# A change to a kernel

A Trainium2 kernel in Tile. Each change is traced through the code before it is run; then its result is given, and at the end why.

## The inputs

From the reference program:

~~~python
D_MODEL = 1024
BATCH = 1
SEQ = 512
DEPTH = 2
MLA_HEADS = 8
MLA_NOPE = 64
MLA_ROPE = 32
MLA_V = 64
Q_LORA = 384
KV_LORA = 256
MLA_WIDTH = MLA_HEADS * MLA_V
DIL_PAIRS = ((128, 1), (512, 4), (2048, 16))
DIL_GROUPS = 3
DIL_HEADS = 8
DIL_HD = 64
DIL_WIDTH = DIL_HEADS * DIL_HD
ROT_DIM = DIL_HD // 4
MIX_WIDTH = MLA_WIDTH + DIL_WIDTH
ROPE_THETA = 500000.0
Q_BLOCK = 128
EPS = 1e-6
IN_SPLITS = (Q_LORA, KV_LORA, MLA_ROPE, MLA_WIDTH, 3 * DIL_GROUPS * DIL_WIDTH, DIL_WIDTH)
IN_WIDTH = Q_LORA + KV_LORA + MLA_ROPE + MLA_WIDTH + 3 * DIL_GROUPS * DIL_WIDTH + DIL_WIDTH
GRID_W = 64
CTX_LEN = 256
N_Q_HEADS = 8
N_KV_HEADS = 2
HEAD_DIM = 64
Q_PER_KV = N_Q_HEADS // N_KV_HEADS
ATTN_WIDTH = N_Q_HEADS * HEAD_DIM
KV_WIDTH = N_KV_HEADS * HEAD_DIM
ROPE_THETA_2 = 10000.0
POOL_WINDOWS = (2, 4, 8, 16)
POOL_GROUP = 128
POOL_WIDTH = POOL_GROUP * len(POOL_WINDOWS)
SG_GROUPS = 4
SG_GROUP_WIDTH = 128
SG_CHUNK = 128
SG_WIDTH = SG_GROUPS * SG_GROUP_WIDTH
CONV_K = 3
def setup_inputs(seed=0):
    out = dict(first_inputs(seed))
    for name, value in second_inputs(seed + 1).items():
        if name != "x":
            out[name + "_2"] = value
    return out
def setup_inputs(seed=0):
    import zlib
    import numpy as np
    out = dict(_drawn_inputs(seed))
    spreads = {}
    factors = {'norm_g': 8.0,
     'q_norm_g': 8.0,
     'kv_norm_g': 8.0,
     'ctx_2': 5.451,
     'q_gain_2': 8.0,
     'k_gain_2': 8.0,
     'sg_gain_2': 4.651,
     'router_g_b_2': 20.897,
     'router_e_b_2': 22.484,
     'sg_b_2': 3.356}
    for name, (base, spread) in spreads.items():
        noise = np.random.default_rng([zlib.crc32(name.encode()), seed]).standard_normal(out[name].shape)
        drawn = base * np.exp(spread * noise) if base else spread * noise
        out[name] = __import__('jax').numpy.asarray(drawn.astype(out[name].dtype))
    for name, factor in factors.items():
        out[name] = (out[name] * factor).astype(out[name].dtype)
    return out
~~~

## The kernel

This version passes the check below. Parts that the changes do not touch are left out, as marked.

~~~python
from itertools import chain, islice, repeat, zip_longest
import ml_dtypes
import numpy as np
import concourse.bass as bass
import concourse.tile as tile
from concourse import mybir
F32 = mybir.dt.float32
F32R = mybir.dt.float32r
BF16 = mybir.dt.bfloat16
I32 = mybir.dt.int32
U32 = mybir.dt.uint32
AF = mybir.ActivationFunctionType
# ... lines 13 to 18 left out
P = 128
# ... lines 20 to 38 left out
def layout(inp):
# ... lines 40 to 46 left out
    for L in range(2):
        wk = _kp(w[L])
        wc.append(_cat([wk[:, :, 0:336], wk[:, :, 336:672]]))
        vs = []
        for half in range(2):
            for g in range(3):
                c0 = 1184 + ((g * 3 + 2) * 8 + 4 * half) * 64
                vs.append(wk[:, :, c0 : c0 + 256])
        wv.append(_cat(vs))
        qs = []
        for hp in range(4):
            for t, g in QK_ORDER:
                qs.append(wk[:, :, _dil_cols(g, t, hp)])
        wqk.append(_cat(qs))
        gs = []
        for c0 in (672, 5792):
            for hp in range(4):
                gs.append(wk[:, :, c0 + hp * P : c0 + (hp + 1) * P])
        wg.append(_cat(gs))
# ... lines 66 to 68 left out
        for half in range(2):
            cols = [h * 96 + 64 + half * 16 + j for h in range(8) for j in range(16)]
            ms.append(uq[:, :, cols])
        for half in range(2):
            cols = [h * 128 + 64 + d for h in range(4 * half, 4 * half + 4) for d in range(64)]
            ms.append(ukv[:, :, cols])
        for hp in range(4):
            cols = [h * 96 + d for h in (2 * hp, 2 * hp + 1) for d in range(64)]
            ms.append(uq[:, :, cols])
            cols = [h * 128 + d for h in (2 * hp, 2 * hp + 1) for d in range(64)]
            ms.append(ukv[:, :, cols])
        wm.append(_cat(ms))
        ok = _kp(f["w_out"][L])
        os_ = []
        for grp in range(4):
            for n in range(2):
                os_.append(ok[:, 2 * grp : 2 * grp + 2, n * 512 : (n + 1) * 512])
        wo.append(_cat(os_))
# ... lines 87 to 124 left out
    for key in ("even_w_out_2", "odd_w_out_2"):
        ok = _kp(f[key][0])
        mo.append(_cat([
# ... lines 128 to 137 left out
    for L in range(2):
        for e in range(16):
            gk, uk, dk = _kp(f["w_gate_2"][L, e]), _kp(f["w_up_2"][L, e]), _kp(f["w_down_2"][L, e])
            gu = np.concatenate([gk, uk], axis=2)
            me.append(_cat([gu, dk[:, :, 0:512], dk[:, :, 512:1024]]))
# ... lines 143 to 146 left out
def constants():
# ... lines 148 to 191 left out
    for w in (2, 4, 8, 16):
        ic.append(w / (np.clip(tt + w - w // 2, 0, S) - np.clip(tt - w // 2, 0, S)))
# ... lines 194 to 208 left out
class Phase:
# ... lines 210 to 219 left out
    def __exit__(self, *a):
# ... lines 221 to 223 left out
        for tags in self.groups:
            for tag in tags:
                k.of.pop(tag, None)
# ... lines 227 to 230 left out
class K:
    def __init__(self, tc, ins, sb, ps, dr):
        self.tc, self.nc, self.I, self.sb, self.ps, self.dr = tc, tc.nc, ins, sb, ps, dr
# ... lines 234 to 238 left out
        self.of = {}
# ... lines 240 to 246 left out
    def t(self, shape, tag, bufs, dt=F32):
        pool = self.sb if tag in ("wraw", "whi", "wlo", "cath", "catl") else self.two if tag == "big" else self.of.get(tag, self.pool)
        if TAGS is not None:
            n = int(np.prod(shape[1:])) * (2 if dt == BF16 else 4)
            key = (pool.name, tag)
            TAGS[key] = max(TAGS.get(key, 0), n * bufs)
        return pool.tile(shape, dt, tag=tag, bufs=bufs, name=self.nm(tag))
# ... lines 254 to 273 left out
    def bank(self, tag, dt=F32):
        bufs = {"mm": 3, "s": 2, "pt": 2, "av": 1}[tag]
        return self.ps.tile([P, 512], dt, tag=tag, bufs=bufs, name=self.nm("ps" + tag))
    def raw(self, src, off, n):
        raw = self.t([P, n], "wraw", 4)
        self.nc.sync.dma_start(raw, src[:, off : off + n])
        return raw
    def weights(self, src, off, n, gate=None, raw=None, sub=None, tag=None):
        nc = self.nc
        if raw is None:
            raw = self.raw(src, off, n)
        if gate is not None:
            m = gate.shape[-1]
            r3 = raw.rearrange("p (a b) -> p a b", b=m)
            nc.gpsimd.tensor_tensor(r3, r3, gate.unsqueeze(1).to_broadcast([P, n // m, m]), ALU.mult)
        hi = self.t([P, n], *(tag or ("whi", 3)), F32R)
        lo = self.t([P, n], *(tag or ("wlo", 3)), F32R)
        self.split_to(hi, lo, raw, sub)
        if self.extra is not None:
            for _ in range(self.rate):
                next(self.extra, None)
        return hi, lo
    def mm3(self, out, lhs, rhs, first, last):
        mm = self.nc.tensor.matmul
        mm(out, lhs[0], rhs[0], start=first, stop=False)
        mm(out, lhs[0], rhs[1], start=False, stop=False)
        mm(out, lhs[1], rhs[0], start=False, stop=last)
    def fm(self, w, nk, rhs):
        acc = self.bank("mm")
        for c in range(nk):
            wc = (w[0][:, c * P : (c + 1) * P], w[1][:, c * P : (c + 1) * P])
            self.mm3(acc, wc, rhs[c], c == 0, c == nk - 1)
        return acc
    def copy(self, out, in_):
        self.flip ^= 1
        if self.flip:
            self.nc.scalar.activation(out, in_, AF.Copy)
        else:
            self.nc.vector.tensor_copy(out, in_)
    def rsqrt(self, ss, n, eps=True):
        out = []
        run(self.rsqrt_steps(ss, n, out.append, eps))
# ... lines 316 to 339 left out
    def split_to(self, hi, lo, src, sub=None):
        self.nc.scalar.activation(hi, src, AF.Copy)
        (sub or self.nc.vector).tensor_tensor(lo, src, hi.bitcast(F32), ALU.subtract)
    def transpose_norm(self, xn, hT, i):
        run(self.norm_steps(xn, hT, i))
    def norm_steps(self, xn, hT, i):
        nc = self.nc
        for q in range(2):
            pt = self.bank("pt")
            for j in range(4):
                k = 4 * q + j
                nc.tensor.transpose(pt[:, j * P : (j + 1) * P], xn[:, k * P : (k + 1) * P], self.ident)
            src = pt.rearrange("p (k t) -> p k t", k=4)
            c0 = i * P
            ks = slice(4 * q, 4 * q + 4)
            self.split_to(hT[0][:, ks, c0 : c0 + P], hT[1][:, ks, c0 : c0 + P], src)
# ... lines 356 to 366 left out
def weave(units, fill):
    total, done, j = sum(c for c, _ in fill), 0.0, 0
    for u, unit in enumerate(units):
# ... lines 370 to 374 left out
def block1_layer(k, L, x, hT):
    nc, I, t, fm = k.nc, k.I, k.t, k.fm
# ... lines 377 to 384 left out
    def wc_weights(half):
        return [
            k.weights(I["wc"][L], half * 2688 + k0_ * 336, nk * 336, raw=raws[k0_ // 3] if half == 0 else None,
                      tag=("v4", 10) if half == 0 and k0_ < 6 else None, sub=nc.gpsimd if L and half == 0 else None)
            for k0_, nk in chunks
        ]
    def latents(half, i):
        acc = k.bank("mm")
        for c in range(8):
            w = wc[half][c // 3]
            o = (c % 3) * 336
            k.mm3(acc[:, 0:336], tok(c, slice(i * P, (i + 1) * P)),
                  (w[0][:, o : o + 336], w[1][:, o : o + 336]), c == 0, c == 7)
        dst = cts[i][:, half * 336 : (half + 1) * 336]
        if L and half == 0:
            nc.scalar.activation(dst, acc[:, 0:336], AF.Copy)
# ... lines 401 to 412 left out
    def normal(i, xn):
# ... lines 414 to 416 left out
        elif not L:
            wc.append(wc_weights(0))
    if L:
# ... lines 420 to 426 left out
        def turned(i):
            nc.scalar.activation(us[i], us[i], AF.Copy, scale=rss[i])
            return k.norm_steps(us[i], hT, i)
        with k.tc.manual_schedule(engines={ENG.PE, ENG.SP, ENG.Pool, ENG.Activation, ENG.DVE}):
# ... lines 431 to 448 left out
            wc.append(wc_weights(1))
# ... lines 450 to 457 left out
    def qk(hp):
        out = qks[hp] = {}
        tiles = []
        R = []
        def block(b):
            if b % 4 == 0:
                R.append(t([P, 512], "rope", 3))
            tt, g = QK_ORDER[b]
            acc = fm(k.weights(I["wqk"][L], (hp * 6 + b) * 1024, 1024), 8, hfm)
            if (tt, g) == (1, 0):
# ... lines 468 to 471 left out
                nc.scalar.activation(body, acc, AF.Copy)
            else:
                dst = body = t([P, 512], "qk", 10)
                nc.scalar.activation(
                    dst.rearrange("p (r l) -> p r l", r=4),
                    acc.rearrange("p (l r) -> p r l", r=4),
                    AF.Copy,
# ... lines 479 to 481 left out
            tiles.append(body)
# ... lines 483 to 485 left out
        def rope():
            dil_cs = t([P, 2, 512], "v4", 10)
            nc.sync.dma_start(dil_cs, I["dil_cs"])
            for j in range(2):
# ... lines 490 to 495 left out
                else:
                    for sl, perm in ((slice(0, 32), "p (r l) -> p r l"), (slice(32, 64), "p (r l) -> p l r")):
# ... lines 498 to 504 left out
    def vproj(half):
        vs = vss[half] = {}
        ws = {}
        def tile(g, i):
            if i == 0:
                base = (half * 3 + g) * 2048
                ws[g] = [k.weights(I["wv"][L], base + c * 1024, 1024) for c in range(2)]
                vs[g] = t([P, 4, 256], "v4", 10)
            acc = k.bank("mm")
            sl = slice(i, 512, 4) if g else slice(i * P, (i + 1) * P)
            for c in range(8):
                w, o = ws[g][c // 4], (c % 4) * 256
                k.mm3(acc[:, 0:256], tok(c, sl), (w[0][:, o : o + 256], w[1][:, o : o + 256]), c == 0, c == 7)
            if g:
                nc.scalar.activation(vs[g][:, i, :], acc[:, 0:256], AF.Copy, scale=0.5)
            else:
                for src, dst in ((0, 64), (64, 0)):
                    nc.scalar.activation(vs[g][dst : dst + 64, (i + (src > 0)) % 4, :], acc[src : src + 64, 0:256], AF.Copy, scale=0.5)
        return [(2.6, lambda g=g, i=i: tile(g, i)) for g in (1, 2, 0) for i in range(4)]
    def gate(which, hp):
        def step():
            acc = fm(k.weights(I["wg"][L], (which * 4 + hp) * 1024, 1024), 8, hfm)
# ... lines 527 to 530 left out
    def wout(grp, ws=None):
        ws = ws or []
        def halves(i):
            if not ws:
                ws.extend(k.weights(I["wo"][L], grp * 2048 + n * 1024, 1024) for n in range(2))
            cat = cats[grp]
            for n in range(2):
                acc = k.bank("mm")
                for b in range(2):
                    cs = slice(i * P, (i + 1) * P)
                    w = ws[n]
                    k.mm3(acc, (cat[0][:, b, cs], cat[1][:, b, cs]),
# ... lines 543 to 547 left out
    def proj(hp):
        w = []
        def query():
            w.append(k.weights(I["wm"][L], 1792 + hp * 640, 640, tag=None if hp else ("k0", 2)))
            qa = fm(w[0], 3, cT[0:3])
            for e in range(2):
                h = 2 * hp + e
                q = t([96, 512], "qk", 10)
                nc.scalar.activation(q[0:64, :], qa[e * 64 : e * 64 + 64, :], AF.Copy, scale=-MLA_SCALE)
# ... lines 557 to 559 left out
        def key():
            ka = fm((w[0][0][:, 384:640], w[0][1][:, 384:640]), 2, cT[3:5])
            for e in range(2):
# ... lines 563 to 565 left out
                mq[2 * hp + e].append(kt)
# ... lines 567 to 573 left out
    if len(wc) < 2:
        wc.append(wc_weights(1))
# ... lines 576 to 591 left out
    def latent(b):
        pt = k.bank("pt")
        for i in range(4):
            nc.tensor.transpose(pt[:, i * P : (i + 1) * P], cts[i][:, b * P : (b + 1) * P], ident)
        c_ = t([P, 2, 512], "v4", 10, F32R)
        nc.scalar.activation(c_[:, 0, :], pt, AF.Copy, scale=gs[:, b : b + 1])
        nc.vector.scalar_tensor_tensor(c_[:, 1, :], pt, gs[:, b : b + 1], c_[:, 0, :].bitcast(F32), op0=ALU.mult, op1=ALU.subtract)
        cT.append((c_[:, 0, :], c_[:, 1, :]))
# ... lines 600 to 616 left out
    pt = k.bank("pt")
    for i in range(4):
        nc.tensor.transpose(pt[0:32, i * P : (i + 1) * P], ko[:, i, :], ident)
    krT = t([32, 512], "krT", 1)
    k.copy(krT, pt[0:32, :])
    w1 = k.weights(I["wm"][L], 0, 768)
    w2 = k.weights(I["wm"][L], 768, 1024)
    qx = []
    for b in range(2):
        qx.append(fm((w1[0][:, b * 384 : (b + 1) * 384], w1[1][:, b * 384 : (b + 1) * 384]), 3, cT[0:3]))
# ... lines 627 to 637 left out
    for half in range(2):
        v = t([P, 4, 256], "v4", 10)
        for i in range(4):
            acc = k.bank("mm")
            for c in range(2):
                o = half * 512 + c * 256
                ct = cT[3 + c]
                k.mm3(acc[:, 0:256], (ct[0][:, i * P : (i + 1) * P], ct[1][:, i * P : (i + 1) * P]),
                      (w2[0][:, o : o + 256], w2[1][:, o : o + 256]), c == 0, c == 1)
            nc.scalar.activation(v[:, i, :], acc[:, 0:256], AF.Copy, scale=0.5)
        vm.append(v)
# ... lines 649 to 657 left out
    def scores(u):
# ... lines 659 to 662 left out
        rows = slice(e * 64, e * 64 + 64)
# ... lines 664 to 667 left out
        cs = slice(i * P, (i + 1) * P)
        if not dil:
            q, kt = mq[hh]
            nc.tensor.matmul(sp, q[:, cs], kt, start=True, stop=True)
# ... lines 672 to 674 left out
        else:
# ... lines 676 to 685 left out
            nc.tensor.matmul(sp[:, 256:384], q1[rows, cs], k1[rows, cs], start=True, stop=True)
            nc.tensor.matmul(sp[:, 384:512], q2[rows, cs], k2[rows, cs], start=True, stop=True)
# ... lines 688 to 691 left out
    def transposed(u):
        h, i = u // 4, u % 4
        hd = heads[h]
        pt = k.bank("pt")
        for j in range(4):
            nc.tensor.transpose(pt[:, j * P : (j + 1) * P], hd.pr[i][:, j * P : (j + 1) * P], ident)
# ... lines 698 to 701 left out
        k.copy(dst, pt.rearrange("p (j q) -> p j q", j=4))
    def values(h):
        dil, hh = h // 8, h % 8
        e, hp = hh % 2, hh // 2
        rows = slice(e * 64, e * 64 + 64)
# ... lines 707 to 732 left out
        if e == 1:
# ... lines 734 to 743 left out
            k.split_to(cat[0][:, hp % 2, :], cat[1][:, hp % 2, :], sg)
# ... lines 745 to 766 left out
    for w, fill in enumerate(fills):
# ... lines 768 to 770 left out
    if L:
        k.kvw = [k.weights(I["ew"], c * 1024, 1024) for c in range(2)]
    w3 = wout(3, [k.weights(I["wo"][L], 6144 + n * 1024, 1024, tag=("v4", 10) if n else None) for n in range(2)])
# ... lines 774 to 781 left out
def adaln(k, rows):
    nc, I, t = k.nc, k.I, k.t
# ... lines 784 to 792 left out
    for L in range(2):
# ... lines 794 to 802 left out
        for j in (*range(16, 48), *range(16)):
            if L == 0 and j == 0:
                sC = cond("c_ctx")
            w = t([P, D], "wraw", 4)
# ... lines 807 to 842 left out
def wout2(k, src, grp, cat, x, g1B):
    ws = [k.weights(src, (grp * 2 + n) * 1024, 1024, gate=g1B[:, n * 512 : (n + 1) * 512]) for n in range(2)]
    def tiles():
        for i in range(4):
            for n in range(2):
                acc = k.bank("mm")
                for b in range(2):
                    cs = slice(i * P, (i + 1) * P)
                    w = ws[n]
                    k.mm3(acc, (cat[0][:, b, cs], cat[1][:, b, cs]),
# ... lines 853 to 857 left out
def token_acc(k, ws, lhs, nk, acc=None, c0=None):
    acc = k.bank("mm") if acc is None else acc
    for c in range(nk) if c0 is None else range(c0, c0 + 4):
        w = ws[c // 4]
        o = (c % 4) * 256
        k.mm3(acc[:, 0:256], lhs(c), (w[0][:, o : o + 256], w[1][:, o : o + 256]), c == 0, c == nk - 1)
    return acc
def tokmajor(k, ws, lhs, nk, dst):
    k.copy(dst, token_acc(k, ws, lhs, nk)[:, 0:256])
def hparts(hT):
    fmv = [(hT[0][:, c, :], hT[1][:, c, :]) for c in range(8)]
    def tok(i):
        sl = slice(i * P, (i + 1) * P)
        return lambda c: (hT[0][:, c, sl], hT[1][:, c, sl])
    return fmv, tok
def ctx_steps(k):
    nc, I, t = k.nc, k.I, k.t
# ... lines 875 to 887 left out
    def project(i):
# ... lines 889 to 892 left out
        acc = token_acc(k, k.kvw, lambda c: (aT[i][0][:, c, :], aT[i][1][:, c, :]), 8)
        nc.scalar.activation(T[:, i, :], acc[:, 0:256], AF.Copy)
# ... lines 895 to 901 left out
    def scale():
        T, rs = Tc["t"], []
        yield from k.rsqrt_steps(Tc["ss"], 4, rs.append)
# ... lines 905 to 908 left out
    def keys():
        T = Tc["t"]
        pt = k.bank("pt")
        for i in range(2):
            nc.tensor.transpose(pt[:, i * P : (i + 1) * P], T[:, i, 0:128], k.ident)
        KcT = t([P, D], "v4", 10)[:, 0:256]
        nc.scalar.activation(KcT, pt[:, 0:256], AF.Copy)
# ... lines 916 to 918 left out
def twice(k, dst, src):
    for half in (slice(0, 64), slice(64, 128)):
        k.nc.scalar.activation(dst[0][half, :], src, AF.Copy)
        k.nc.vector.tensor_tensor(dst[1][half, :], src, dst[0][half, :].bitcast(F32), ALU.subtract)
def even_mixer(k, x, rows):
    nc, I, t = k.nc, k.I, k.t
# ... lines 925 to 949 left out
    def final(i):
        nc.scalar.activation(x[:, i, :], x[:, i, :], AF.Copy, scale=rss[i][:, 0:1])
# ... lines 952 to 968 left out
    def finish(h0, nh):
        hs = slice(h0 * 64, (h0 + nh) * 64)
        for i in range(4):
            sq = t([P, 768], "pr", 3)[:, 0 : nh * 64]
            nc.scalar.activation(sq, T[i][:, hs], AF.Square, scale=0.125)
            v.tensor_reduce(ss[:, h0 * 4 + i * nh : h0 * 4 + (i + 1) * nh], sq.rearrange("p (h d) -> p h d", d=64), AX.X, ALU.add)
            a3 = T[i][:, hs].rearrange("p (h d) -> p h d", d=64)
            nc.gpsimd.tensor_tensor(a3, a3, gB[:, h0 : h0 + nh, :], ALU.mult)
            a5 = T[i][:, hs].rearrange("p (h a b d) -> p h a b d", h=nh, a=2, b=2)
# ... lines 978 to 988 left out
        for i in range(4):
            a3 = T[i][:, hs].rearrange("p (h d) -> p h d", d=64)
            v.tensor_tensor(a3, a3, rs[:, i * nh : (i + 1) * nh].unsqueeze(2).to_broadcast([P, nh, 64]), ALU.mult)
    def normal(i):
        acc = k.bank("mm")
# ... lines 994 to 996 left out
        nc.scalar.activation(T[i][:, 0:128], acc[:, 0:128], AF.Copy)
        nc.scalar.activation(V[:, i, :], acc[:, 128:256], AF.Copy)
    project, scale, keys = k.ctx
    turned = lambda i: k.norm_steps(us[i], hT, i)
    with k.tc.manual_schedule(engines={ENG.PE, ENG.SP, ENG.Pool, ENG.Activation, ENG.DVE}):
# ... lines 1002 to 1025 left out
        ahead = [k.weights(I["ew"], 2048, 1024)]
# ... lines 1027 to 1031 left out
    def query_weights(n):
        ws = ahead + [k.weights(I["ew"], (2 + 2 * n + c) * 1024, 1024) for c in range(len(ahead), 2)]
        ahead.clear()
        return ws
    def query(n, ws):
        for i in range(4):
            tokmajor(k, ws, tok(i), 8, T[i][:, 128 + n * 256 : 128 + (n + 1) * 256])
    pooled, cats = {}, {}
    def pool_weights(b):
        return k.weights(I["ew"], (6 + b) * 1024, 1024)
    def pool_means(b, w=None):
        acc = k.fm(w or pool_weights(b), 8, hfm)
# ... lines 1044 to 1046 left out
        nc.scalar.activation(p[:, 64:576], acc, AF.Copy)
        w = 2 << b
        wp = t([P, 512], *k.v4)
        nc.scalar.activation(wp, acc, AF.Copy, scale=float(w))
# ... lines 1051 to 1062 left out
    def pool_mix(b):
# ... lines 1064 to 1069 left out
        nc.scalar.activation(hi, y, AF.Copy, scale=psc[:, b : b + 1])
        v.scalar_tensor_tensor(lo, y, psc[:, b : b + 1], hi.bitcast(F32), op0=ALU.mult, op1=ALU.subtract)
    def wout(grp):
        tiles = []
        def half(i):
            if i == 0:
                tiles.append(wout2(k, I["mo"][0], grp, cats[grp], x, g1B))
# ... lines 1077 to 1079 left out
    def queries(hp):
        ptq = k.bank("pt")
        for i in range(4):
            nc.tensor.transpose(ptq[:, i * P : (i + 1) * P], T[i][:, (hp + 1) * P : (hp + 2) * P], ident)
        for e in range(2):
            rows_ = slice(e * 64, e * 64 + 64)
            Q = Qs[(hp, e)] = t([P, 512], "Q", 4, F32R)
            nc.scalar.activation(Q[0:64, :], ptq[rows_, :], AF.Copy, scale=-0.125)
            v.scalar_tensor_tensor(Q[64:128, :], ptq[rows_, :], -0.125, Q[0:64, :].bitcast(F32), op0=ALU.mult, op1=ALU.subtract)
    def scores(u):
        hp, i, e = u // 8, u % 8 // 2, u % 2
        g, cs = hp // 2, slice(i * P, (i + 1) * P)
        sx, sc = k.bank("s"), k.bank("mm")
        for part in range(2):
            nc.tensor.matmul(sx, Qs[(hp, e)][:, cs], Kx[g][part], start=part == 0, stop=part == 1)
        for part in range(2):
            nc.tensor.matmul(sc[:, 0:256], Qs[(hp, e)][:, cs], Kc[g][part], start=part == 0, stop=part == 1)
# ... lines 1097 to 1107 left out
    def transposed(u):
        PT = PTs[u] = t([P, 6, P], "PT", 4)
        for nk, o in ((4, 0), (2, 4)):
            pt = k.bank("pt")
            for j in range(nk):
                nc.tensor.transpose(pt[:, j * P : (j + 1) * P], prs[u][:, (o + j) * P : (o + j + 1) * P], ident)
            k.copy(PT[:, o : o + nk, :], pt[:, 0 : nk * P].rearrange("p (j q) -> p j q", j=nk))
    def values(u):
        hp, i = u // 8, u % 8 // 2
        g, cs = hp // 2, slice(i * P, (i + 1) * P)
        if i == 0:
            k.av = k.bank("av")
        for kt in range(6):
            vv = V[:, kt, g * 64 : g * 64 + 64] if kt < 4 else ckv[:, kt * P - 256 + g * 64 : kt * P - 192 + g * 64]
            for e in range(2):
                nc.tensor.matmul(k.av[e * 64 : e * 64 + 64, cs], vv, PTs[u - 1 + e][:, kt, :], start=kt == 0, stop=kt == 5)
        if i == 3:
# ... lines 1125 to 1127 left out
            k.split_to(cat[0][:, hp % 2, :], cat[1][:, hp % 2, :], k.av)
# ... lines 1129 to 1136 left out
    ws = query_weights(1)
    finish(0, 6)
    query(1, ws)
# ... lines 1140 to 1146 left out
    ptx = k.bank("pt")
# ... lines 1148 to 1164 left out
    for w, fill in enumerate(fills):
# ... lines 1166 to 1168 left out
def odd_mixer(k, x, rows):
    nc, I, t = k.nc, k.I, k.t
# ... lines 1171 to 1184 left out
    for n in range(2):
        ws = k.ahead[2 * n : 2 * n + 2]
        if n:
            ws.append(k.weights(I["ow"], 3072, 1024))
        for i in range(4):
            tokmajor(k, ws, tok(i), 8, v[:, i, n * 256 : (n + 1) * 256])
# ... lines 1191 to 1200 left out
    def block(kind, b):
        return k.fm(k.weights(I["ow"], (4 + kind * 4 + b) * 1024, 1024), 8, hfm)
    def conv(b, cat):
        hx = t([P, 512], "qk", 8)
        nc.scalar.activation(hx, block(0, b), AF.Copy)
# ... lines 1206 to 1214 left out
        k.split_to(cat[0][:, b % 2, :], cat[1][:, b % 2, :], zc)
    def spatial(g, cat):
# ... lines 1217 to 1223 left out
        k.split_to(cat[0][:, g % 2, :], cat[1][:, g % 2, :], y)
# ... lines 1225 to 1247 left out
SMALL = ("iota", "tri", "info", "rw", "lg", "sm", "cmp", "rank", "G", "lgr", "gm", "ge", "gsum", "e2", "w1", "w2", "sec", "We", "Ws",
         "Ab", "pos", "pos16", "most", "over", "oh", "row", "spread", "ix", "ws", "vinf", "vpos", "ivx", "ivw",
         "rs_v2", "rs_y2", "rs_h2", "rs_u2")
def moe(k, L, x, rows, out):
    nc, I, t, tc = k.nc, k.I, k.t, k.tc
# ... lines 1253 to 1274 left out
    def turned(i):
        src = ys[i]
        tT = tTs[i] = xgs[i].rearrange("p (c t) -> p c t", c=8)
        for q in range(2):
            pt = k.bank("pt")
            for j in range(4):
                nc.tensor.transpose(pt[:, j * P : (j + 1) * P], src[:, (4 * q + j) * P : (4 * q + j + 1) * P], ident)
            nc.scalar.activation(tT[:, 4 * q : 4 * q + 4, :], pt.rearrange("p (k t) -> p k t", k=4), AF.Copy)
    def logits(i):
# ... lines 1284 to 1286 left out
        nc.scalar.activation(lgr[:, i, :], o, AF.Copy)
# ... lines 1288 to 1290 left out
    def scaled(i, engine):
        engine.tensor_tensor(ys[i], x[:, i, :], A, ALU.mult)
# ... lines 1293 to 1297 left out
    def modulate(i, engine, cs=slice(0, D)):
        if engine is v:
            v.scalar_tensor_tensor(ys[i][:, cs], ys[i][:, cs], rss[i], sh[:, cs], op0=ALU.mult, op1=ALU.add)
        else:
            nc.scalar.activation(ys[i][:, cs], ys[i][:, cs], AF.Copy, scale=rss[i])
            engine.tensor_tensor(ys[i][:, cs], ys[i][:, cs], sh[:, cs], ALU.add)
        if cs.stop == D:
# ... lines 1305 to 1320 left out
        r = rank[:, i, :].rearrange("p (g e) -> p g e", e=4)
        v.tensor_reduce(r, gt, AX.X, ALU.add)
        yield
        v.tensor_scalar(G[:, i, :], rank[:, i, 0:4], 0.0, None, op0=ALU.is_equal)
        yield
        Gb = G[:, i, :].unsqueeze(2).to_broadcast([P, 4, 4])
        v.scalar_tensor_tensor(Ab[:, i, :].rearrange("p (g e) -> p g e", e=4), r[:, 1:5, :], 2.0, Gb, op0=ALU.is_lt, op1=ALU.mult)
        yield
    def before(i):
        o = rt[:, i * 16 : i * 16 + 16]
        for j in range(i):
            nc.tensor.matmul(o, tri[:, P : 2 * P], Ab[:, j, :], start=j == 0, stop=False)
        nc.tensor.matmul(o, tri[:, 0:P], Ab[:, i, :], start=i == 0, stop=True)
    def spots():
        o = rt[:, 0:64].rearrange("p (i e) -> p i e", e=16)
        v.tensor_scalar(pos, Ab, -8192.0, 8192.0, op0=ALU.mult, op1=ALU.add)
        v.tensor_tensor(pos16, pos, o, ALU.add)
        v.tensor_tensor(pos, pos, o, ALU.add)
    def second(i):
        r = rank[:, i, :].rearrange("p (g e) -> p g e", e=4)
        Gb = G[:, i, :].unsqueeze(2).to_broadcast([P, 4, 4])
        v.scalar_tensor_tensor(sec[:, i, :].rearrange("p (g e) -> p g e", e=4), r[:, 1:5, :], 1.0, Gb, op0=ALU.is_equal, op1=ALU.mult)
    def places(dst, e_pos, e_info, c0=0, c1=5):
        oh = t([P, 4, P], "oh", 2, BF16)
        o = dst[:, c0:c1]
        if c0 == 0:
            nc.tensor.matmul(o, tri[:, P : 2 * P], tri[:, 2 * P + 16 : 2 * P + 16 + c1], start=True, stop=False)
        v.tensor_tensor(oh, iota.unsqueeze(1).to_broadcast([P, 4, P]), e_pos.to_broadcast([P, 4, P]), ALU.is_equal)
        for i in range(4):
            nc.tensor.matmul(o, oh[:, i, :], e_info[:, i, c0:c1], start=c0 > 0 and i == 0, stop=i == 3)
    def indices(src, n, nm):
        gi = t([P, n], nm, 5, U32)
        with nc.allow_low_precision(reason="sums of small whole numbers"):
            v.tensor_reduce(gi, src[:, :, 0:2], AX.X, ALU.add)
        return gi
    def slot_weights(src, n, nm):
        ws = t([P, n], nm, 5)
        v.tensor_reduce(ws, src[:, :, 2:5], AX.X, ALU.add)
        return ws
    idx, wts = [], []
    def place(e0, n, c0=0, c1=5):
        pix = rt[:, 64:144].rearrange("p (e c) -> p e c", c=5)
        for e in range(e0, e0 + n):
            places(pix[:, e, :], pos16[:, :, e : e + 1], info[:, :, e, :], c0, c1)
        if c0 == 0:
            gi = indices(pix[:, e0 : e0 + n, :], n, "ix")
            idx.extend(gi[:, j : j + 1] for j in range(n))
        if c1 == 5:
            ws = slot_weights(pix[:, e0 : e0 + n, :], n, "ws")
            wts.extend(ws[:, j : j + 1] for j in range(n))
    def fetch(gi, xg):
        nc.gpsimd.indirect_dma_start(
            out=xg, out_offset=None, in_=tscr, in_offset=bass.IndirectOffsetOnAxis(ap=gi, axis=0),
            bounds_check=S - 1, oob_is_err=False,
        )
        return xg
    wsrc = lambda e: I["me"][L * 16 + e]
    def gate_up(e):
        raw = t([P, 4096], "big" if e % 4 < 2 else "bigm", 2)
        for c2 in range(2):
            hs = slice(c2 * 2048, (c2 + 1) * 2048)
            nc.sync.dma_start(raw[:, hs], wsrc(e)[:, hs])
        return [raw[:, c * 1024 : (c + 1) * 1024] for c in range(4)]
    def transposed(pts):
        xT = (t([P, 8, P], "xTh", 2, F32R), t([P, 8, P], "xTl", 2, F32R))
        for q, pt in enumerate(pts):
            ks = slice(4 * q, 4 * q + 4)
            k.split_to(xT[0][:, ks, :], xT[1][:, ks, :], pt.rearrange("p (k t) -> p k t", k=4))
        return xT
    def turn(xg):
        def banks():
            for q in range(2):
                pt = k.bank("pt")
                for j in range(4):
                    nc.tensor.transpose(pt[:, j * P : (j + 1) * P], xg[:, (4 * q + j) * P : (4 * q + j + 1) * P], ident)
                yield pt
        return transposed(banks())
    raws = [gate_up(e) for e in range(4)]
    raw0 = raws[0]
    pre = []
# ... lines 1401 to 1413 stand in the diff
        logits(0)
        modulate(0, nc.gpsimd)
        k.arrive(1)
        square(2)
        scaled(2, v)
        turned(1)
        k.arrive(1)
        turned(2)
        logits(1)
        modulate(1, nc.gpsimd)
        both(rms(2, 1), route(0))
        modulate(2, v)
        k.arrive(1)
        scaled(3, v)
        square(3)
        logits(2)
        turned(3)
        both(rms(3, 1), route(1))
        modulate(3, v)
        if out is None:
            k.next = brow(k, rows[1], 1, ("cath", 1)), brow(k, rows[1], 0, ("catl", 1))
        logits(3)
        split0(1, nc.gpsimd)
        for i in range(2):
            before(i)
        both(route(2), route(3))
        before(2)
        before(3)
        spots()
        place(0, 1, 0, 2)
        fetch(idx[0], xgs[0])
        split0(2, nc.gpsimd)
        for j in range(4):
            second(j)
        place(1, 3, 0, 2)
        fetch(idx[1], xgs[1])
    def store(y, gi):
        nc.gpsimd.indirect_dma_start(
            out=xbuf, out_offset=bass.IndirectOffsetOnAxis(ap=gi, axis=0), in_=y, in_offset=None,
            bounds_check=S - 1, oob_is_err=False, compute_op=ALU.add,
        )
    def hidden(gu):
        th = t([P, 256], "pr", 2)
        nc.scalar.activation(th, gu[:, 0:256], AF.Tanh, scale=0.5)
        v.scalar_tensor_tensor(th, th, 1.0, gu[:, 0:256], op0=ALU.add, op1=ALU.mult)
        v.tensor_tensor(th, gu[:, 256:512], th, ALU.mult)
        return th
    def up(e):
        xT = turn(fetch(idx[e], xgs[e % 4]) if e > 1 else xgs[e])
        gu = k.bank("s")
        raw = raws[e] if e < len(raws) else gate_up(e)
        for c1 in range(4):
            w = pre[c1] if e == 0 and c1 < 3 else k.weights(None, 0, 1024, raw=raw[c1])
            for cc in range(2):
                c = c1 * 2 + cc
                k.mm3(gu, (xT[0][:, c, :], xT[1][:, c, :]),
# ... lines 1470 to 1489 stand in the diff
            store(y, idx[e])
        return y
    gm, ge, gs = small([P, 4], "gm"), small([P, 4, 4], "ge"), small([P, 4], "gsum")
    e2, w1, w2, Ws = small([P, 4], "e2"), small([P, 4], "w1"), small([P, 4], "w2"), small([P, 4, 16], "Ws")
    def weigh():
        L5 = lg.rearrange("p i (g e) -> p i g e", e=4)
        Gb = G.unsqueeze(3).to_broadcast([P, 4, 4, 4])
        v.tensor_reduce(gm, lg[:, :, 0:4], AX.X, ALU.max)
        v.tensor_tensor(ge, lg[:, :, 0:4], gm.unsqueeze(2).to_broadcast([P, 4, 4]), ALU.subtract)
        nc.scalar.activation(ge, ge, AF.Exp)
        v.tensor_reduce(gs, ge, AX.X, ALU.add)
        v.scalar_tensor_tensor(We, sec, 2.0, Ab, op0=ALU.mult, op1=ALU.subtract)
        Wv = We.rearrange("p i (g e) -> p i g e", e=4)
        v.tensor_tensor(Wv, Wv, L5[:, :, 1:5, :], ALU.mult)
        v.tensor_reduce(e2, We, AX.X, ALU.add)
        nc.scalar.activation(e2, e2, AF.Exp)
        v.scalar_tensor_tensor(gs, e2, 1.0, gs, op0=ALU.add, op1=ALU.mult)
        v.reciprocal(gs, gs)
        v.tensor_scalar(w1, gs, 0.5, None, op0=ALU.mult)
        v.tensor_tensor(w2, w1, e2, ALU.mult)
        v.tensor_tensor(w2, w2, w1, ALU.subtract)
        wide = lambda w: w.unsqueeze(2).to_broadcast([P, 4, 16])
        v.tensor_tensor(We, Ab, wide(w1), ALU.mult)
        v.tensor_tensor(Ws, sec, wide(w2), ALU.mult)
        v.tensor_tensor(We, We, Ws, ALU.add)
        for c in range(2, 4):
            v.tensor_copy(info[:, :, :, c], We)
            v.tensor_tensor(We, We, info[:, :, :, c], ALU.subtract)
        v.tensor_copy(info[:, :, :, 4], We)
    total = k.bank("mm")
    for j in range(4):
        nc.tensor.matmul(total[:, 0:16], tri[:, P : 2 * P], Ab[:, j, :], start=j == 0, stop=j == 3)
    most = small([P, 1], "most")
    v.tensor_reduce(most, total[:, 0:16], AX.X, ALU.max)
    over = small([P, 1], "over", I32)
    v.tensor_scalar(over, most, -float(P), 0.0, op0=ALU.add, op1=ALU.max)
    reg = nc.values_load(over[0:1, 0:1], min_val=0, max_val=S)
    with tc.If(reg > 0):
        spare = t([P, D], "y", 4)
        nc.gpsimd.memset(spare, 0.0)
        weigh()
        with tc.For_i(0, 16, 1) as ev:
            inf = t([P, 4, 5], "vinf", 1, BF16)
            v.tensor_copy(inf, info[:, :, bass.ds(ev, 1), :].rearrange("p i o c -> p i (o c)"))
            for part in range(1, 4):
                ps_ = t([P, 4, 1], "vpos", 1, BF16)
                v.tensor_scalar(ps_, pos[:, :, bass.ds(ev, 1)], -float(P * part), None, op0=ALU.add)
                px = k.bank("mm")
                places(px[:, 0:5], ps_, inf)
                p5 = px[:, 0:5].rearrange("p (e c) -> p e c", c=5)
                gi, wv = indices(p5, 1, "ivx"), slot_weights(p5, 1, "ivw")
                xg = fetch(gi, spare)
                xT = t([P, D], "wraw", 4).rearrange("p (c t) -> p c t", c=8)
                for q in range(2):
                    pt = k.bank("pt")
                    for j in range(4):
                        nc.tensor.transpose(pt[:, j * P : (j + 1) * P], xg[:, (4 * q + j) * P : (4 * q + j + 1) * P], ident)
                    k.copy(xT[:, 4 * q : 4 * q + 4, :], pt.rearrange("p (k t) -> p k t", k=4))
                gu = k.bank("s")
                for c2 in range(4):
                    raw = t([P, 1024], "wraw", 4)
                    nc.sync.dma_start(raw, I["me"][bass.ds(ev + L * 16, 1), :, c2 * 1024 : (c2 + 1) * 1024].rearrange("o p n -> p (o n)"))
                    for cc in range(2):
                        c = c2 * 2 + cc
                        nc.tensor.matmul(gu, xT[:, c, :], raw[:, cc * 512 : (cc + 1) * 512], start=c == 0, stop=c == 7)
                hm = hidden(gu)
# ... lines 1556 to 1562 stand in the diff
                    raw = t([P, 1024], "wraw", 4)
                    o0 = 4096 + n * 1024
                    nc.sync.dma_start(raw, I["me"][bass.ds(ev + L * 16, 1), :, o0 : o0 + 1024].rearrange("o p n -> p (o n)"))
                    acc = k.bank("mm")
                    for c in range(2):
                        nc.tensor.matmul(acc, hs[:, c * P : (c + 1) * P], raw[:, c * 512 : (c + 1) * 512], start=c == 0, stop=c == 1)
                    ns = slice(n * 512, (n + 1) * 512)
# ... lines 1570 to 1575 stand in the diff
            v.tensor_copy(row, idx[15])
            spread = t([P, 4, P], "spread", 1, F32R)
            for i in range(4):
# ... lines 1579 to 1584 stand in the diff
            down(e, hm)
# ... lines 1586 to 1593 stand in the diff
    k.hT = hT = [t([P, 8, 512], "big", 2, F32R) for _ in range(2)]
    A1, sh1 = k.next
    rss.clear()
    us = [t([P, D], "xg", 4) for _ in range(4)]
    def added(i):
        for n in range(2):
            ns = slice(n * 512, (n + 1) * 512)
            acc = k.bank("mm")
            nc.tensor.matmul(acc, spread[:, i, :], yh[:, ns], start=True, stop=False)
            nc.tensor.matmul(acc, spread[:, i, :], yl[:, ns], start=False, stop=True)
            v.tensor_tensor(x[:, i, ns], acc, x[:, i, ns], ALU.add)
            yield
        nc.scalar.activation(t([P, D], "y", 4), x[:, i, :], AF.Square, scale=float(D ** -0.5), accum_out=ss[:, i : i + 1])
        (nc.gpsimd if i else v).tensor_tensor(us[i], x[:, i, :], A1, ALU.mult)
# ... lines 1608 to 1615 stand in the diff
        for n in range(2):
            ns = slice(n * 512, (n + 1) * 512)
            k.split_to(yh[:, ns], yl[:, ns], y[:, ns])
        run(added(0))
        run(added(1))
        both(rms(0, 1), added(2))
        normed(0)
        both(rms(1, 1), added(3))
        k.transpose_norm(us[0], hT, 0)
        normed(1)
        both(rms(2, 1), rms(3, 1))
        k.transpose_norm(us[1], hT, 1)
        normed(2)
        k.transpose_norm(us[2], hT, 2)
        normed(3)
        k.ahead.append(k.weights(I["ow"], 2048, 1024))
        k.transpose_norm(us[3], hT, 3)
def body(tc, I, out, stop=None):
    nc = tc.nc
    with (
        tc.tile_pool(name="sb", bufs=1) as sb,
        tc.tile_pool(name="ps", bufs=1, space=PSUM) as ps,
        tc.tile_pool(name="dr", bufs=1, space=DRAM) as dr,
    ):
        k = K(tc, I, sb, ps, dr)
        x = sb.tile([P, 4, D], F32, name="x")
        def dump():
            for i in range(4):
                nc.sync.dma_start(out[i * P : (i + 1) * P, :], x[:, i, :])
        k.ctx_kv = dr.tile([P, 512], F32, name="ctx_kv")
        k.xbuf = dr.tile([S, D], F32, name="xbuf")
        rows = {}
        def tables():
            k.dil_mask = k.pool.tile([P, 4, 512], BF16, name="dil_mask")
            nc.sync.dma_start(k.dil_mask, I["dil_mask"])
            k.mla_cs_tm = k.pool.tile([P, 2, 4, 16], F32, name="mla_cs_tm")
            nc.sync.dma_start(k.mla_cs_tm, I["mla_cs_tm"])
        with k.phase("two"):
            k.two = k.pool
            with tc.manual_schedule(engines={mybir.EngineType.PE, mybir.EngineType.SP}):
                first = Phase(k, "one", (), True)
                late = Phase(k, "late", (LATE,), False, "right")
                first.__enter__()
                late.__enter__()
                hT = [k.t([P, 8, 512], "big", 2, F32R) for _ in range(2)]
                k.rows = rows
                k.extra = adaln(k, rows)
                k.late = tables
                k.gB = k.t([P, D], "v4", 10)
                for i in range(4):
                    nc.sync.dma_start(x[:, i, :], I["x"][i * P : (i + 1) * P, :])
                    if i == 0:
                        k.ident = k.const("ident", [P, P])
                        nc.sync.dma_start(k.gB, I["norm_g"][0:1, :].to_broadcast([P, D]))
                opened = []
                def turn():
                    if not opened:
                        first.close()
                        opened.append(Phase(k, "early", (EARLY,), False).__enter__())
                        k.v4 = ("e4", 7)
                    else:
                        late.close()
                        opened.append(Phase(k, "even", (), True, "right").__enter__())
                k.turn = turn
                for L in range(2):
                    block1_layer(k, L, x, hT)
                    k.late = None
                k.extra = None
                even_mixer(k, x, rows)
                for ph in reversed(opened):
                    ph.close()
            if stop == "h0m":
                return dump()
            with k.phase("moe0", SMALL, ("v4",), ("xg",), ("y",), ("bigm",)):
                moe(k, 0, x, rows, None)
            if stop == "h1":
                return dump()
            with k.phase("odd", ("PT", "gc", "rope", "pr", "qk", "k0"), ("v4",)):
                odd_mixer(k, x, rows)
            if stop == "h1m":
# ... lines 1696 to 1712 left out
~~~

## The check

Each version is built for the chip and then run in the instruction-level simulator with its race detector on. The run must end, and the outputs must be finite and agree with the reference within bounds. A version can fail by a data race, a semaphore race, a deadlock, NaN or inf, wrong values, a read of memory that it has not written, or a refusal by the build. The simulator fills memory that was never written with NaN and refuses most reads of bytes that still belong to an earlier tile. Tile gives a tile its slot at its first write; tiles of one tag take their slots in the order in which the code first writes them, while other ready work may be reordered; a deadlock over slots is found when the kernel is built.

## Change 1, to the kernel above

~~~diff
--- before.py
+++ after.py
@@ -1401,13 +1401,13 @@
     def split0(c, engine):
         pre.append(k.weights(None, 0, 1024, raw=raw0[c], sub=engine))
     with tc.manual_schedule(engines={ENG.PE, ENG.Pool, ENG.Activation, ENG.DVE}):
-        split0(0, nc.gpsimd)
         k.arrive()
         square(0)
-        scaled(0, nc.gpsimd)
+        scaled(0, v)
         k.arrive()
         square(1)
-        scaled(1, v)
+        scaled(1, nc.gpsimd)
+        split0(0, nc.gpsimd)
         run(rms(0, 2))
         turned(0)
         k.arrive(1)
@@ -1470,20 +1470,23 @@
                       (w[0][:, cc * 512 : (cc + 1) * 512], w[1][:, cc * 512 : (cc + 1) * 512]), c == 0, c == 7)
         hm = hidden(gu)
         return hm
+    downs = []
+    def down_weights(e):
+        for n in range(2):
+            downs.append(k.weights(wsrc(e), 4096 + n * 1024, 1024, sub=nc.gpsimd, tag=None))
     def down(e, hm):
         pt = k.bank("pt")
         for j in range(2):
             nc.tensor.transpose(pt[:, j * P : (j + 1) * P], hm[:, j * P : (j + 1) * P], ident)
-        hs = t([P, 256], "hs", 2)
-        nc.scalar.activation(hs, pt[:, 0:256], AF.Copy)
+        hs = t([P, 256], "hs", 1, F32R), t([P, 256], "hsl", 1, F32R)
+        k.split_to(*hs, pt[:, 0:256])
         y = t([P, D], "y", 4)
-        ws = t([P, 1024], "wraw", 4), t([P, 1024], "wraw", 4)
-        for n, w in enumerate(ws):
-            nc.sync.dma_start(w, wsrc(e)[:, 4096 + n * 1024 : 4096 + (n + 1) * 1024])
-        for n, w in enumerate(ws):
+        for n in range(2):
+            w = downs.pop(0)
             acc = k.bank("mm")
             for c in range(2):
-                nc.tensor.matmul(acc, hs[:, c * P : (c + 1) * P], w[:, c * 512 : (c + 1) * 512], start=c == 0, stop=c == 1)
+                cs = slice(c * 512, (c + 1) * 512)
+                k.mm3(acc, (hs[0][:, c * P : (c + 1) * P], hs[1][:, c * P : (c + 1) * P]), (w[0][:, cs], w[1][:, cs]), c == 0, c == 1)
             ns = slice(n * 512, (n + 1) * 512)
             v.scalar_tensor_tensor(y[:, ns], acc, wts[e], g2B[:, ns], op0=ALU.mult, op1=ALU.mult)
         if e < 15 or out is not None:
@@ -1556,7 +1559,7 @@
                 pt = k.bank("pt")
                 for j in range(2):
                     nc.tensor.transpose(pt[:, j * P : (j + 1) * P], hm[:, j * P : (j + 1) * P], ident)
-                hs = t([P, 256], "hs", 2)
+                hs = t([P, 256], "hs", 1)
                 k.copy(hs, pt[:, 0:256])
                 y = t([P, D], "y", 4)
                 for n in range(2):
@@ -1570,6 +1573,7 @@
                     v.scalar_tensor_tensor(y[:, ns], acc, wv, g2B[:, ns], op0=ALU.mult, op1=ALU.mult)
                 store(y, gi)
     hm = up(0)
+    down_weights(0)
     for e in range(15):
         if e == 3 and out is None:
             row = small([P, 1], "row")
@@ -1579,6 +1583,8 @@
                 v.tensor_scalar(spread[:, i, :], iota, row, -float(P * i), op0=ALU.subtract, op1=ALU.is_equal)
         if e < 14:
             nxt = up(e + 1)
+            if e:
+                down_weights(e)
             if e == 0:
                 weigh()
                 place(0, 4, 2, 5)
@@ -1586,8 +1592,10 @@
             if e < 3:
                 place(4 * e + 4, 4)
             hm = nxt
+    down_weights(14)
     down(14, hm)
     hm = up(15)
+    down_weights(15)
     if out is not None:
         down(15, hm)
         return
@@ -1608,8 +1616,8 @@
     def normed(i):
         v.scalar_tensor_tensor(us[i], us[i], rss[i], sh1, op0=ALU.mult, op1=ALU.add)
     with tc.manual_schedule(engines={ENG.PE, ENG.Pool, ENG.Activation, ENG.DVE, ENG.SP}):
+        y = down(15, hm)
         k.ahead = [k.weights(I["ow"], c * 1024, 1024) for c in range(2)]
-        y = down(15, hm)
         for i in range(4):
             nc.sync.dma_start(x[:, i, :], xbuf[i * P : (i + 1) * P, :])
         yh, yl = t([P, D], "y", 4, F32R), t([P, D], "y", 4, F32R)
~~~

### Trace

1. Diff, in order.
 - Hunk 1: `split0(0, nc.gpsimd)` moves after the two `square`/`scaled` pairs. `scaled(0)` moves to VectorE and `scaled(1)` to GpSimd. Touches `whi`/`wlo` slots and `ys[0]`, `ys[1]`.
 - Hunk 2: adds a list `downs` and `down_weights(e)`. `down` now uses split `hs`/`hsl` (1 buffer each) and `k.mm3` on popped pairs, not two plain `wraw` tiles.
 - Hunk 3: `hs` in the overflow block goes from 2 buffers to 1.
 - Hunks 4 to 6: calls to `down_weights` for 0, 1..13, 14, 15.
 - Hunk 7: `y = down(15, hm)` moves ahead of the two `k.ahead` weights.

2. Hunk 1: does the moved split lose an input or a reader? `raw0 = raws[0]` is loaded by `gate_up(0)` before the manual block, so the bytes have a writer. `pre.append(...)` still comes first among the three `split0` calls, then `split0(1, ...)` and `split0(2, ...)`, so `pre[0..2]` keep their meaning in `up`. ACT program order becomes square 0, square 1, hi copy; the Pool does scaled 1, then the subtract. The subtract waits for the hi copy, and the hi copy waits only for a DMA and a slot. No cycle follows from these printed lines. The bodies of `k.arrive` and `square` are left out; the split now stands behind two more `arrive` calls, so any weight tile those calls take is first written earlier than `pre[0]`.

3. `scaled(0, v)` and `scaled(1, nc.gpsimd)`: `engine.tensor_tensor(ys[i], x[:, i, :], A, ALU.mult)`. `x` is an SBUF tile from pool `sb`. `A` was an operand of both engines in the old text, so it is not in PSUM, which GpSimd could not read. Legal both ways; the cross-engine waits are Tile's.

4. Matching of `downs`. Appends: two for e=0 after `up(0)`. Trip e=0: `up(1)`, no append, `down(0)` pops D0a, D0b. Trip e=1: `up(2)`, append D1a, D1b, `down(1)` pops them. Trip e=7: `up(8)`, D7, `down(7)`. Trip e=13: `up(14)`, D13, `down(13)`, `hm = nxt`. Trip e=14 skips the `if e < 14` body. Then D14, `down(14)`, `up(15)`, D15, `down(15)`. The list is empty after each `down`, and each pair is its own expert's. `downs` is defined inside `moe`, so layer 1 starts fresh.

5. Offsets: `4096 + n * 1024`, 1024 columns, the same slice as the removed DMA. Row chunk c sits at `c * 512`, and `cs = slice(c * 512, (c + 1) * 512)` matches. `raw=None` makes `k.weights` load it through `wraw`; `gate` is None; `k.extra` was set to None before `even_mixer`, so no generator steps run inside.

6. Operand legality. `k.split_to(*hs, pt[:, 0:256])`: ACT reads PSUM and writes F32R in SBUF; VectorE takes one PSUM input and one SBUF input. The Trainium skill's PSUM page forbids two PSUM tensor inputs on VectorE; here there is one. The weight subtract on GpSimd has `raw` and `hi`, both SBUF. `tag=None` gives `("whi", 3)` and `("wlo", 3)`. In `mm3` both sides are F32R, the moving size is 512 and the output is one 2 KiB bank.

7. Accumulation: for n, c=0 gives start on the first of three matmuls; c=1 gives stop on the last of three. Six matmuls form one group per `mm` bank, with no other start in that bank between them. hi·hi + hi·lo + lo·hi drops only lo·lo, so the values stay close to the full product.

8. Slot question, the main one: `whi` has 3 slots, and D0a, D0b hold two across `up(1)`, which stands before `down(0)` in the code. First writes: pre0, pre1, pre2, U0_3, D0a, D0b, U1_0..U1_3. U0_3 waits for pre0's matmuls; D0a and D0b take the slots of pre1 and pre2. U1_0 takes U0_3's slot after its matmuls. With any free slot usable, U1_1 takes U1_0's, and so on: the chain runs in one slot.

9. If the slots instead went strictly in turn, U1_1 would want D0a's slot, so `down(0)` would have to run before the end of `up(1)`. What does `down(0)` need? `hm` of `up(0)`, a `pt` bank, `hs`, `y`, `mm` banks, and `wts[0]` from `weigh` and `place(0, 4, 2, 5)`. `turn` of `up(1)` takes its `pt` banks earlier, and those depend on `xgs[1]` and the `xTh`/`xTl` slots, freed by `up(0)` and its successor, not on U1_1. The `pr` tile of `hidden(1)` comes second of two. This stretch is outside `manual_schedule`, so PE may take `down(0)`'s ready matmuls first. No closed wait either way.

10. Middle trip e=5: `up(6)` stands in the code after `down(4)`, whose matmuls are the last readers of D4 and need none of `up(6)`'s tiles. Then D5a, D5b take slots and `down(5)` follows with no other weight tile between. At e=13 and 14 the code order is U14, D13, down 13, D14, down 14, U15, D15: each pair's `down` stands before the next request for a weight tile and needs none of the later ones.

11. The tail, where all five engines follow program order. D15a, D15b hold two slots. `y = down(15, hm)` is first, then `k.ahead` asks for two: the first takes the third slot, freed by U15_3's matmuls, the second waits for D15a, whose matmuls precede it on PE and need nothing later. With the old order the second ahead tile's ACT copy would stand before `down(15)`'s own `hs` copy; the move removes that. The third ahead tile uses D15b's slot, also already read. `wraw` has four slots, and each raw is freed by its split.

12. `hs` with one buffer: `down(e+1)`'s ACT copy waits for `down(e)`'s matmuls, which never depend on a later `hs`. In the overflow loop the copy of the next part waits for the previous two matmuls. That block stands before `hm = up(0)` and takes no `whi`, so the three held `pre` tiles do not matter there. Tag `hs` keeps 1024 bytes in F32 and F32R alike.

13. Space: `hs` was 2 × 1024 bytes; now `hs` and `hsl` are 1024 each. No growth. `whi`, `wlo`, `wraw` keep their counts.

14. `pt` in `down` is read by ACT and then VectorE, the second through `hi`, so those two are ordered. `y` in the tail is written by two VectorE instructions before `k.split_to(yh..., yl..., y...)`, as named.

15. Weighing: no race, cycle or unwritten read found. The riskiest new access is the pair D0a/D0b held across `up(1)`; it is closed by the one free slot of three cycling through U1_0..U1_3. The tail is closed by `y = down(15, hm)` standing before `k.ahead`. Residual doubt lies in the left-out `k.arrive`. The forecast is a pass.

Verdict before the run: it passes the check (chance of passing: 86 in 100).

### Result

The version passed the check.

## Why change 1 passed

A near version deadlocked:

~~~text
DeadlockException: Deadlock detected!
Tile whi_2978_14082 (needed by I-14084, InstActivation from kernel.py::341) is waiting for a slot of tag 'whi' of pool 'sb' (bufs=3); all of that tag's slots are held by whi_2963_14056, whi_2966_14062, whi_2975_14076.
Tile wraw_3061_14598 (needed by I-14599, InstDMACopy from kernel.py::279) is waiting for a slot of tag 'wraw' of pool 'sb' (bufs=4); all of that tag's slots are held by wraw_2977_14080, wraw_3022_14262, wraw_3037_14413, wraw_3056_14563.
If the tiles on a line above must be live at the same time, raise bufs= for their tag or give some of them another tag.
  line 1717, in kernel: with tile.TileContext(nc) as tc:
~~~

From that version to this one:

~~~diff
--- before.py
+++ after.py
@@ -1474,5 +1474,5 @@
     def down_weights(e):
         for n in range(2):
-            downs.append(k.weights(wsrc(e), 4096 + n * 1024, 1024, sub=(None, nc.gpsimd)[n], tag=None))
+            downs.append(k.weights(wsrc(e), 4096 + n * 1024, 1024, sub=nc.gpsimd, tag=None))
     def down(e, hm):
         pt = k.bank("pt")
@@ -1617,6 +1617,6 @@
         v.scalar_tensor_tensor(us[i], us[i], rss[i], sh1, op0=ALU.mult, op1=ALU.add)
     with tc.manual_schedule(engines={ENG.PE, ENG.Pool, ENG.Activation, ENG.DVE, ENG.SP}):
+        y = down(15, hm)
         k.ahead = [k.weights(I["ow"], c * 1024, 1024) for c in range(2)]
-        y = down(15, hm)
         for i in range(4):
             nc.sync.dma_start(x[:, i, :], xbuf[i * P : (i + 1) * P, :])
~~~

The easiest place to break was the tail, under `manual_schedule` with Activation and PE in its engine set. `down_weights(15)` leaves two `whi` tiles live until `down(15, hm)` multiplies by them; the tag has three slots, and `k.ahead` wants two more. With `y = down(15, hm)` first, the matmuls that free D15's slots need nothing from `k.ahead`.

The near version had the reverse order. Its message fits by name counts: `whi_2963` and `whi_2966` are three apart, like consecutive `weights` calls (raw, hi, lo), so likely D15's pair. Six names follow (two `hT`, four `us`), then likely the first ahead tile, `whi_2975`. The second, `whi_2978`, found no slot. Its Activation copy stood in program order before the `hs` copy inside `down(15)`, whose matmuls alone could free D15's tiles. The `wraw` line likely follows from this: `wraw_2977` is the blocked tile's own raw.

The rule, three slots against tiles held in a fixed engine order, comes from the code and the message.

On a chip. No chip run of this version is shown, and a pass in the simulator leaves that open.

The trace in hindsight. The forecast was right. Step 11 decided it, naming both the two held D15 tiles and the `hs` copy that the old order would have put behind the second ahead tile; the near run's message supports this. Step 9 is false in "slots, freed by `up(0)` and its successor": `xTh` and `xTl` have 2 slots each, so `up(1)` takes the second and needs no release by `up(0)`, and `up(2)` comes later. Step 12 is false in "the previous two matmuls": in the overflow loop `hs` is read by two matmuls for each of two `n`, so the next copy waits for four; the conclusion stands. Steps 8 and 9 weighed two guessed slot policies; the pass settles that the build found no cycle there. The doubt in steps 2 and 15 over the left-out `k.arrive` is settled for the build and this run.

To carry over. When weight tiles are loaded ahead of their use, count the tag's live slots at the next fixed-order block, and check that neither the instructions releasing them nor any instruction that those depend on (here the `hs` copy) stands behind a later request for that tag on the same engine.
